# One hybrid layer: sparse attention, state-space scan and MLP

A Trainium2 kernel in raw Bass, and a series of changes to it. Each change is traced through the code, then its result is given.

The kernel runs one layer over 256 tokens with hand-placed semaphores on five engine queues. The sync engine streams weight chunks; the scalar and vector engines split each into high and low parts in a ring of four slots, `LEAD` slots ahead of the tensor engine. Attention heads, convolutions and scan groups run as hooks tied to slots of these chunks, and share the PSUM banks `TR`, `X6` and `X7`. Per-event counts such as `s_tr`, `s_tra` and `s_trd`, and per-stage counts such as `s_ex`, `s_xs` and `s_e3d`, order the engines. In the starting kernel, a drain raises each of those three stage counts to 1 before the attention loop.

## The inputs

The reference program's inputs, by name, type and shape:

~~~text
x: float32 [1, 256, 2048]
positions: int32 [1, 256]
norm_mix_w: float32 [1, 2048]
w_in: float32 [1, 2048, 19568]
cmp_pos_k: float32 [1, 32, 128]
cmp_pos_v: float32 [1, 32, 128]
cmp_k_w1: float32 [1, 4096, 128]
cmp_k_w2: float32 [1, 128, 128]
cmp_v_w1: float32 [1, 4096, 128]
cmp_v_w2: float32 [1, 128, 128]
conv_w: float32 [1, 4, 6144]
conv_b: float32 [1, 6144]
dt_bias: float32 [1, 64]
a_log: float32 [1, 64]
ssm_d: float32 [1, 64]
ssm_norm_w: float32 [1, 4096]
w_proj_nsa: float32 [1, 2048, 2048]
w_proj_ssm: float32 [1, 4096, 2048]
w_out: float32 [1, 2048, 2048]
norm_mlp_w: float32 [1, 2048]
w_up: float32 [1, 2048, 8192]
w_down: float32 [1, 8192, 2048]
norm_final_w: float32 [2048]
~~~

## The kernel

This version passes the check below. Parts that the changes do not touch are left out, as marked.

~~~python
from contextlib import ExitStack
import numpy as np
import concourse.bass as bass
from concourse import mybir
F32 = mybir.dt.float32
F32R = mybir.dt.float32r
BF16 = mybir.dt.bfloat16
I32 = mybir.dt.int32
ALU = mybir.AluOpType
ACT = mybir.ActivationFunctionType
AX = mybir.AxisListType
ds = bass.ds
P = 128
S = 256
D = 2048
HD = 128
NH = 16
NG = 4
CMP, STR = 32, 16
NCMP = (S - CMP) // STR + 1
SCALE = float(HD) ** -0.5
NEG = -1e30
TINY = 1e-30
EPS = 1e-6
SG = 8
SH = 64
DI = 4096
XBCW = DI + 2 * SG * P
NC = 512
KT = 16
RING = 4
LEAD = 3
# ... lines 33 to 38 left out
SMALL = 3 * NH + SH
CN1, CSN, CN2, CCB, CCW, CPK, CPV = 0, 16, 48, 64, 112, 304, 336
C_SMALL, C_KC, C_VC, C_KS, C_VS, C_KW, C_VW, C_AT = 0, 1, 2, 3, 4, 5, 6, 7
C_PA = C_AT + 16
# ... lines 43 to 47 left out
C_WO = C_PB2 + 4
C_MLP = C_WO + 4
C_END = C_MLP + 32
E_U, E_KC, E_VC, E_KS, E_KW, E_AT = 0, 4, 5, 6, 7, 8
PER_AT = 10
EQ, EBC = 0, 3
EPT = (1, 4, 6, 8)
EPV = (2, 5, 7, 9)
# ... lines 56 to 59 left out
E_WO = E_PB2 + 4
E_MLP = E_WO + 4
SL_S, SL_PT, SL_PV = (12, 17, 22, 25), (15, 22, 25, 28), (17, 24, 27, 30)
SL_Q, SL_BC = 10, 19
N_SMALL = 17
XA_X0 = C_PA
XA_UP = XA_X0 + 16
SS_WO = 2 + 2 * SG + 8
def build(nc, a, out):
    ctx = ExitStack()
    with ctx:
        def sb(name, shape, dt=F32, c=ctx):
            return c.enter_context(nc.sbuf_tensor(name, shape, dt))
        def sem(name):
            return ctx.enter_context(nc.semaphore(name))
        acc = [[ctx.enter_context(nc.psum_tensor(f"acc{i}{t}", [P, NC], F32)) for t in range(2)] for i in range(2)]
        TR = [ctx.enter_context(nc.psum_tensor(f"tr{b}", [P, NC], F32)) for b in range(2)]
        X6 = ctx.enter_context(nc.psum_tensor("x6", [P, NC], F32))
        X7 = ctx.enter_context(nc.psum_tensor("x7", [P, NC], F32))
# ... lines 79 to 85 left out
        GA = sb("GA", [P, 2, D])
        GB = sb("GB", [P, 2, D])
        BCT = sb("BCT", [P, KT, S])
        H = BCT[:, :, :].rearrange("p a b -> p (a b)").rearrange("p (t n) -> p t n", t=2)
        XR = sb("XR", [P, 2, NC])
        Y = sb("Y", [P, 2, NC])
        COLS = sb("COLS", [P, 368])
# ... lines 93 to 98 left out
        DT = sb("DT", [P, 2, SH])
        DA = sb("DA", [P, 2, SH])
        ACS = sb("ACS", [P, 2, SH])
        DST = sb("DST", [P, SH])
        EA1 = sb("EA1", [P, SH])
        DBC = sb("DBC", [P, SH])
        GR = sb("GR", [P, NH, 6])
        CWs = sb("CWs", [P, 5, 4])
        SS = sb("SS", [P, 16])
        SS2 = sb("SS2", [P, 2, 4])
        VV = sb("VV", [P, 4])
        RS = sb("RS", [P, 4])
# ... lines 111 to 199 left out
        def split_lo(dve, C, j):
# ... lines 201 to 203 left out
            dve.tensor_tensor(lo[:, sl, :, 0:n], raw[:, sl, :, 0:n], hi[:, sl, :, 0:n].bitcast(F32),
                              ALU.subtract).then_inc(s_lo, 1)
        def slots(eng, split, C, n, hooks, last=False):
            for s in range(n):
                g = s + LEAD
                if not (last and g >= n):
                    split(eng, C + g // 8, g % 8)
                for h in hooks.get(s, ()):
                    h()
        def mm_chunk(pe, C, par, Lh, Ll, hooks, s0=0, need=None, n=NC):
            if not (isinstance(C, int) and C < 2):
                pe.wait_ge(s_acc, C - 1)
            for j in range(8):
                sl = j % RING
                for (se, v) in (need or {}).get(j, ()):
                    pe.wait_ge(se, v)
                pe.wait_ge(s_lo, 8 * C + j + 1)
                for kk in range(2):
                    k = 2 * j + kk
                    for t in range(2):
                        o = acc[par][t][:, 0:n]
                        xh, xl = Lh[:, k, t * P:(t + 1) * P], Ll[:, k, t * P:(t + 1) * P]
                        wh, wl = hi[:, sl, kk, 0:n], lo[:, sl, kk, 0:n]
                        pe.matmul(o, xh, wh, start=(k == 0), stop=False)
                        pe.matmul(o, xh, wl, start=False, stop=False)
                        x = pe.matmul(o, xl, wh, start=False, stop=(k == KT - 1))
                x.then_inc(s_mm, 1)
                for h in hooks.get(s0 + j, ()):
                    h()
        def pe_event(pe, e, ready=()):
            if not (isinstance(e, int) and e == 0):
                pe.wait_ge(s_tra, 2 * e)
                pe.wait_ge(s_trd, e)
            for (se, v) in ready:
                pe.wait_ge(se, v)
        def pe_turn(pe, e, src, ready=(), banks=None, sm=None):
            if banks is None:
                pe_event(pe, e, ready)
            else:
                for (se, v) in ready:
                    pe.wait_ge(se, v)
            for b in range(2):
                for ct in (2 * b, 2 * b + 1):
                    for t in range(2):
                        x = pe.transpose((banks or TR)[b][:, (ct % 2) * S + t * P:(ct % 2) * S + (t + 1) * P],
                                         src[:, t, ct * P:(ct + 1) * P], identf[:, :])
                x.then_inc(sm or s_tr, 1)
        def act_split_t(act, e, Lh, k0, wc=None, banks=None, sm=None, done=None):
            for b in range(2):
                act.wait_ge(sm or s_tr, 2 * e + b + 1)
                for c in range(2):
                    ct = 2 * b + c
                    o = Lh[:, k0 + ct, :] if isinstance(k0, int) else Lh[:, ds(k0 + ct, 1), :]
                    src = (banks or TR)[b][:, c * S:(c + 1) * S]
                    if not isinstance(k0, int):
                        src = src.unsqueeze(1)
                    x = act.activation(o, src, ACT.Copy, scale=wc[:, ct:ct + 1] if wc is not None else 1.0)
                x.then_inc(done or s_tra, 1)
        def dve_split_t(dve, e, Lh, Ll, k0, wc=None, banks=None, sa=None, done=None):
            for b in range(2):
                dve.wait_ge(sa or s_tra, 2 * e + b + 1)
                for c in range(2):
                    ct = 2 * b + c
                    dyn = not isinstance(k0, int)
                    o = Ll[:, ds(k0 + ct, 1), :] if dyn else Ll[:, k0 + ct, :]
                    h = Lh[:, ds(k0 + ct, 1), :] if dyn else Lh[:, k0 + ct, :]
# ... lines 270 to 277 left out
        XCT = sb("XCT", [P, 8, S])
        XC = XCT[:, 0:4, :]
        TH = XCT[:, 4:8, :]
        XP = XCT[:, :, :].rearrange("p a s -> p (a s)")[:, 0:CMP * NG * NCMP].rearrange(
# ... lines 282 to 289 left out
        NAT = view(4 * P, "p (n c) -> p n c", n=4)
        zz = view(P)
        KV = view(NG * S, "p (g s) -> p g s", g=NG)
        HT = view(NG * NCMP)
        HS = view(NG * NCMP)
        KCN = view(2 * HD, "p (n d) -> p n d", n=2)[0:NG * NCMP, :, :]
        W2 = view(2 * HD, "p (n d) -> p n d", n=2)
        ROWS = view(3 * SH, "p (n h) -> p n h", n=3)
        SM = view(2 * SMALL, "p (t n) -> p t n", t=2)
        TM = view(10 * SH, "p (n t h) -> p n t h", n=5, t=2)
        ANG = view(3 * SH, "p (n h) -> p n h", n=3)
        KK = view(3 * SH, "p (n h) -> p n h", n=3)
        RR = Y[:, 0, 0:6 * SH].rearrange("p (f n h) -> p f n h", f=2, n=3)
        def QT(r0, r1):
            t, b = r0 // 2, r0 % 2
            return GB[:, t, D - NC + b * S:D - NC + (b + r1 - r0) * S]
        def V_(t, b):
            return V3[:, 2 * t + b, :] if t + b < 2 else GA[:, 1, D - NC:D]
        VCB = GA[0:NCMP, 0, D - NC:D].rearrange("p (g d) -> p g d", g=NG)
        flat_y = Y[:, :, :].rearrange("p t n -> p (t n)")
        PTS = flat_y[:, 0:768].rearrange("p (n q) -> p n q", n=2)
        PTC = flat_y[0:NCMP, 768:1024].rearrange("p (n q) -> p n q", n=2)
        pre = ExitStack()
        TAB = sb("TAB", [P, 2, 3, P], c=pre)
        KT_ = sb("KT", [P, 2, NG, S], c=pre)
        V3 = sb("V", [P, 3, NC], c=pre)
        PB = sb("PB", [P, 768], c=pre)
        VSs = sb("VSs", [P, 2, 2, HD], c=pre)
        KCT = sb("KCT", [P, NG, NCMP], c=pre)
        VCs = sb("VCs", [NCMP, HD], c=pre)
        MX = sb("MX", [P, 6], c=pre)
        NM = sb("NM", [P, 6], c=pre)
        SUM = sb("SUM", [P, 6], c=pre)
        SCB = sb("SCB", [P, 2, NCMP], c=pre)
        EC = sb("EC", [P, 2, NCMP], c=pre)
        PC = sb("PC", [P, 2, NCMP], c=pre)
        CM1 = sb("CM1", [P, 2, NCMP], c=pre)
        CNEG = sb("CNEG", [P, 2, NCMP], c=pre)
        POSI = sb("POSI", [P, 3], I32, c=pre)
        POS = sb("POS", [P, 3], c=pre)
        pre.close()
        post = ExitStack()
        XTOK = sb("XTOK", [P, 2, NC], c=post)
        XDT = sb("XDT", [P, 2, NC], c=post)
        XDS = sb("XDS", [P, NC], c=post)
# ... lines 335 to 338 left out
        W = sb("W", [P, 4, NC], c=post)
        ZT = sb("ZT", [P, 2, NC], c=post)
        post.close()
        flat_th = TH.rearrange("p a s -> p (a s)")
        CBB = flat_th[:, 0:3 * P].rearrange("p (n l) -> p n l", n=3)
        ST = flat_th[:, NC:2 * NC]
        XD = XTOK
        ZR = XR
        block = ctx.enter_context(nc.Block())
        def heads4(x):
            return x.rearrange("p (h d) -> p h d", h=4)
        def heads8(x):
            return x.rearrange("p (h d) -> p h d", h=8)
# ... lines 352 to 355 left out
        def _(sp):
            for t in range(2):
                sp.dma_start(GA[:, t, :], x_rows[:, t, :]).then_inc(s_x, 16)
            w_na = a["w_proj_nsa"].rearrange("(k p) c -> p k c", p=P)
            w_ss = a["w_proj_ssm"].rearrange("(k p) c -> p k c", p=P)
            w_ou = a["w_out"].rearrange("(k p) c -> p k c", p=P)
            w_up = a["w_up"].rearrange("(k p) c -> p k c", p=P)
            w_dn = a["w_down"].rearrange("(k p) c -> p k c", p=P)
            load_chunk(sp, C_SMALL, w_in, 0, 0, extra=[(w_in, NG0, 0, 3 * NH), (w_in, DT0, 3 * NH, SH)])
            for C, c0 in ((C_KC, KC0), (C_VC, VC0), (C_KS, KS0), (C_VS, VS0), (C_KW, KW0), (C_VW, VW0)):
                load_chunk(sp, C, w_in, 0, c0)
            with sp.Fori(0, NG) as i:
                for k, c0 in enumerate((0, XBC0 + DI, GATE0, GATE0 + D)):
                    load_chunk(sp, C_AT + 4 * i + k, w_in, 0, c0 + NC * i)
            with sp.Fori(0, 2) as i:
                for k in range(2):
                    load_chunk(sp, C_PA + 2 * i + k, w_na, 0, 2 * NC * i + NC * k)
            load_chunk(sp, C_X0, w_in, 0, XBC0)
            load_chunk(sp, C_X0 + 1, w_in, 0, Z0)
            with sp.Fori(0, 4) as i:
                load_chunk(sp, C_L1 + 2 * i, w_in, 0, XBC0 + NC + NC * i)
                load_chunk(sp, C_L1 + 2 * i + 1, w_in, 0, Z0 + NC + NC * i)
            with sp.Fori(0, 2) as i:
                for k in range(2):
                    load_chunk(sp, C_PB1 + 2 * i + k, w_ss, 0, 2 * NC * i + NC * k)
            with sp.Fori(0, 3) as i:
                load_chunk(sp, C_L2 + 2 * i, w_in, 0, XBC0 + 5 * NC + NC * i)
                load_chunk(sp, C_L2 + 2 * i + 1, w_in, 0, Z0 + 5 * NC + NC * i)
            for n in range(4):
                load_chunk(sp, C_PB2 + n, w_ss, KT, NC * n)
            for n in range(4):
                load_chunk(sp, C_WO + n, w_ou, 0, NC * n)
            with sp.Fori(0, 4) as i:
                for k in range(4):
                    load_chunk(sp, C_MLP + 8 * i + k, w_up, 0, D * i + NC * k)
                for k in range(4):
                    load_chunk(sp, C_MLP + 8 * i + 4 + k, w_dn, KT * i, NC * k)
            for t in range(2):
                sp.wait_ge(s_fin, t + 1)
                sp.dma_start(out_rows[:, t, :], GB[:, t, :]).then_inc(s_out, 16)
            sp.wait_ge(s_out, 32)
        @block.gpsimd
        def _(pool):
# ... lines 399 to 441 left out
            def stage_conv(tile):
                taps = COLS[:, CCW:CCW + 192].rearrange("p (i t) -> p i t", i=4)
                pool.tensor_copy(CWs[:, 0:4, :], taps[:, :, ds(tile, 4)]).then_inc(s_cw, 1)
                pool.tensor_copy(CWs[:, 4, :], COLS[:, ds(tile + CCB, 4)]).then_inc(s_cw, 1)
# ... lines 446 to 450 left out
                pool.wait_ge(s_tr, 2 * e)
                pool.wait_ge(s_tra, 2 * e)
                pool.wait_ge(s_trd, e)
                for kt in range(2):
                    for b in range(2):
                        pool.tensor_copy(VSs[:, kt, b, :], V_(kt, b)[:, ds(HD * i, HD)]).then_inc(s_stage, 1)
                pool.tensor_copy(VCs[:, :].unsqueeze(1), VCB[:, ds(i, 1), :]).then_inc(s_stage, 1)
                stage_conv(32 + 4 * i)
            def stage_scan(g):
                pool.wait_ge(s_e3d, g + 1)
                pool.tensor_copy(BTg[:, :].unsqueeze(1), BCT[:, ds(g, 1), :]).then_inc(s_pg, 1)
                pool.tensor_copy(CTg[:, :].unsqueeze(1), BCT[:, ds(g + 8, 1), :]).then_inc(s_pg, 1)
                pool.tensor_copy(dAg[:, :, :], DA[:, :, ds(8 * g, 8)]).then_inc(s_pg, 1)
                pool.tensor_copy(NWs[:, :], COLS[:, ds(4 * g + CSN, 4)]).then_inc(s_pg, 1)
            def skip_term(g, e):
                pool.wait_ge(s_trd, e + 1)
                for t in range(2):
                    pool.tensor_tensor(heads8(XD[:, t, :]), heads8(XTOK[:, t, :]),
                                       DBC[:, ds(8 * g, 8)].unsqueeze(2).broadcast_to([P, 8, SH]),
                                       ALU.mult).then_inc(s_xdd, 1)
            def rsqrt(n, o, i_):
                pool.wait_ge(s_v, n)
                pool.tensor_tensor(o, i_, mhalf[:, 0:2], ALU.pow).then_inc(s_pow, 1)
# ... lines 474 to 477 left out
            def scan_iteration(i, t, e):
                stage_scan(t - 1)
                pool.wait_ge(s_trd, e)
                stage_conv(4 * t)
                rsqrt(1 + t, RS[:, 0:2], VV[:, 0:2])
                skip_term(t, e + 1)
# ... lines 484 to 497 left out
        def _(pe):
# ... lines 499 to 503 left out
            for n in range(4):
                pe_turn(pe, E_U + n, GB[:, :, NC * n:NC * (n + 1)], [(s_u, n + 1)])
            mm_chunk(pe, C_SMALL, 0, LAh, LAl, {}, n=SMALL, need={2 * n: [(s_trd, n + 1)] for n in range(4)})
            def cumsum():
                pe.wait_ge(s_dts, 2)
# ... lines 509 to 528 left out
            def compress_v2():
# ... lines 530 to 534 left out
                x.then_inc(s_hid, 1)
            mm_chunk(pe, C_KC, 1, LAh, LAl, {5: [cumsum]})
            mm_chunk(pe, C_VC, 0, LAh, LAl, {2: [lambda: pe_turn(pe, E_KC, XR, [(s_acc, C_KC + 1)])],
                                             6: [lambda: compress(0)]})
            mm_chunk(pe, C_KS, 1, LAh, LAl, {0: [compress_k2],
                                             2: [lambda: pe_turn(pe, E_VC, XR, [(s_acc, C_VC + 1)])],
                                             4: [compress_k3], 6: [lambda: compress(1)]})
            mm_chunk(pe, C_VS, 0, LAh, LAl, {0: [compress_v2],
                                             2: [lambda: pe_turn(pe, E_KS, Y, [(s_rope, 1)])]})
            mm_chunk(pe, C_KW, 1, LAh, LAl, {})
            mm_chunk(pe, C_VW, 0, LAh, LAl, {2: [lambda: pe_turn(pe, E_KW, Y, [(s_rope, 2)])]})
            def scores(i, r, e):
                n = 4 * i + r
                pe.wait_ge(s_tra, 2 * e + 2)
                pe.wait_ge(s_trd, e + 1)
                pe.wait_ge(s_stage, 5 * i + 5)
                pe.wait_ge(s_ex, n + 1)
                q0, q1 = QT(r, r + 1)[:, 0:P], QT(r, r + 1)[:, P:S]
                for b in range(2):
                    pe.matmul(X6[:, b * S + P:b * S + S], identb[:, :], maskq[:, :], start=(b == 0), stop=False,
                              skip_group_check=True)
                for b in range(2):
                    pe.matmul(X6[:, b * S:(b + 1) * S], q1, KT_[:, b, ds(i, 1), :].rearrange("p o s -> p (o s)"), start=False, stop=(b == 1),
                              skip_group_check=True)
                pe.matmul(X7[:, 0:S].rearrange("p (b k) -> p b k", b=2), identb[:, :],
                          maskq[:, :].unsqueeze(1).broadcast_to([P, 2, P]), start=True, stop=False, skip_group_check=True)
# ... lines 561 to 566 left out
            def turn_probs(i, r, e):
                pe_event(pe, e, [(s_p, 4 * i + r + 1)])
                for b in range(2):
                    pe.transpose(TR[b][:, 0:P], PB[:, 512 + P * b:512 + P * (b + 1)], identf[:, :])
# ... lines 571 to 573 left out
            def values(i, r, e):
                pe_event(pe, e)
                for b in range(2):
                    pe.matmul(TR[0][:, 0:S], VSs[:, 0, b, :], PTS[:, b, 0:S], start=(b == 0), stop=False,
# ... lines 578 to 583 left out
            with pe.Fori(0, NG) as i:
                C, e = C_AT + 4 * i, E_AT + PER_AT * i
                hooks = {SL_Q: [lambda: pe_turn(pe, e + EQ, Y, [(s_rope, i + 3)])],
                         SL_BC: [lambda: pe_turn(pe, e + EBC, XR, [(s_acc, C + 2)])]}
                for r in range(4):
                    hooks.setdefault(SL_PV[r], []).append(lambda r=r: values(i, r, e + EPV[r]))
                for r in range(4):
                    hooks.setdefault(SL_PT[r], []).append(lambda r=r: turn_probs(i, r, e + EPT[r]))
                for r in range(4):
                    hooks.setdefault(SL_S[r], []).append(lambda r=r: scores(i, r, e))
                for k in range(4):
                    mm_chunk(pe, C + k, (C_AT + k) % 2, LAh, LAl,
                             {s - 8 * k: v for s, v in hooks.items() if s // 8 == k})
            with pe.Fori(0, 2) as i:
                for k in range(2):
                    mm_chunk(pe, C_PA + 2 * i + k, (C_PA + k) % 2, LBh, LBl, {}, need={7: [(s_trd, E_X0)]})
            def scan_cb(g):
                pe.wait_ge(s_pg, 4 * g + 4)
                pe.wait_ge(s_e3d, g + 1)
                pe.transpose(X7[:, 2 * P:3 * P], BTg[:, 0:P], identf[:, :])
                for c in range(2):
                    x = pe.matmul(X7[:, c * P:(c + 1) * P], BTg[:, c * P:(c + 1) * P], CTg[:, c * P:(c + 1) * P],
                                  start=True, stop=True)
                x.then_inc(s_cb, 1)
            def scan_decay(g, b):
                c, hb = b // 2, b % 2
                if b:
                    pe.wait_ge(s_sub, 4 * g + b)
                pe.matmul(X6[:, :].rearrange("p (h l) -> p h l", h=4), identb[:, :],
                          maskt[:, :].unsqueeze(1).broadcast_to([P, 4, P]), start=True, stop=False, skip_group_check=True)
                for h in range(4):
                    x = pe.matmul(X6[:, h * P:(h + 1) * P], dAg[:, c, 4 * hb + h:4 * hb + h + 1].broadcast_to([P, P]),
                                  tri[:, :], start=False, stop=(h == 3), skip_group_check=True)
                x.then_inc(s_dk, 1)
            def scan_state(g):
                pe.wait_ge(s_cbc, g + 1)
                pe.wait_ge(s_xd, g + 1)
                pe.matmul(X7[:, :], CBB[:, 2, :], XDS[:, :], start=True, stop=True).then_inc(s_st, 1)
# ... lines 622 to 626 left out
            def scan_y0(g):
                pe.wait_ge(s_stc, g + 1)
                pe.wait_ge(s_w, 4 * g + 2)
                scan_y(0).then_inc(s_y0, 1)
            def scan_y1(g):
                pe.wait_ge(s_y0d, g + 1)
                pe.wait_ge(s_w, 4 * g + 4)
                pe.matmul(X6[:, :], CTg[:, P:S], ST[:, :], start=True, stop=True)
                scan_y(1).then_inc(s_ey, 1)
            def scan_turn_y(g):
                pe_turn(pe, None, Y, [(s_yn, g + 1)], banks=(X6, X7), sm=s_e3)
            def scan_hooks(g):
                return {0: [lambda: scan_cb(g), lambda: scan_decay(g, 0)], 2: [lambda: scan_decay(g, 1)],
                        3: [lambda: scan_state(g)], 4: [lambda: scan_decay(g, 2)], 5: [lambda: scan_y0(g)],
                        6: [lambda: scan_decay(g, 3)], 8: [lambda: scan_y1(g)], 12: [lambda: scan_turn_y(g)]}
            def turn_back(e, m):
                pe_event(pe, e, [(s_xs, m + 2)])
                for t in range(2):
                    for ct in range(4):
                        x = pe.transpose(TR[t][:, ct * P:(ct + 1) * P], XC[:, ct, t * P:(t + 1) * P], identf[:, :])
                    x.then_inc(s_tr, 1)
            def scan_iteration(C, par, e, m, g=None):
                hooks = scan_hooks(g) if g is not None else {}
                hooks[9] = [lambda: pe_turn(pe, e, XR, [(s_acc, C + 1)])]
                hooks[13] = [lambda: turn_back(e + 1, m)]
                for k in range(2):
                    mm_chunk(pe, C + k, (par + k) % 2, LAh, LAl, {s - 8 * k: v for s, v in hooks.items() if s // 8 == k})
            scan_iteration(C_X0, C_X0 % 2, E_X0, 4)
            with pe.Fori(0, 4) as i:
                scan_iteration(C_L1 + 2 * i, C_L1 % 2, E_L1 + 2 * i, 5 + i, i)
            with pe.Fori(0, 2) as i:
                for k in range(2):
                    mm_chunk(pe, C_PB1 + 2 * i + k, (C_PB1 + k) % 2, LBh, LBl, {}, need={0: [(s_e3d, 5)]})
            with pe.Fori(0, 3) as i:
                scan_iteration(C_L2 + 2 * i, C_L2 % 2, E_L2 + 2 * i, 9 + i, i + 4)
            for s, v in scan_hooks(7).items():
                for h in v:
                    h()
            for n in range(4):
                hooks = {2: [lambda: pe_turn(pe, E_PB2 + n - 1, Y, [(s_mg, n)])]} if n else {}
                mm_chunk(pe, C_PB2 + n, (C_PB2 + n) % 2, LBh, LBl, hooks, need={6: [(s_e3d, 9)]})
            for n in range(4):
                hooks = ({2: [lambda: pe_turn(pe, E_WO + n - 1, H[:, :, NC * (n - 1):NC * n], [(s_acc, C_WO + n)])]} if n
                         else {2: [lambda: pe_turn(pe, E_PB2 + 3, Y, [(s_mg, 4)])]})
                mm_chunk(pe, C_WO + n, (C_WO + n) % 2, LAh, LAl, hooks, need={6: [(s_trd, E_PB2 + 4)]})
            pe_turn(pe, E_WO + 3, H[:, :, 3 * NC:4 * NC], [(s_acc, C_WO + 4)])
            with pe.Fori(0, 4) as i:
                C, e = C_MLP + 8 * i, E_MLP + 4 * i
                for k in range(4):
                    hooks = {2: [lambda: pe_turn(pe, e + k - 1, Y, [(s_ff, 4 * i + k)])]} if k else {}
                    mm_chunk(pe, C + k, (C_MLP + k) % 2, LBh, LBl, hooks, need={6: [(s_trd, E_MLP)]})
                for k in range(4):
                    hooks = {} if k else {2: [lambda: pe_turn(pe, e + 3, Y, [(s_ff, 4 * i + 4)])]}
                    mm_chunk(pe, C + 4 + k, (C_MLP + k) % 2, LAh, LAl, hooks, need={6: [(s_trd, e + 4)]})
        @block.scalar
        def _(act):
            def take(C, par, o, n=NC, func=ACT.Copy, scale=1.0):
                act.wait_ge(s_mm, 8 * C + 8)
                act.activation(o, acc[par][0][:, 0:n], func, scale=scale).then_inc(s_xa, 1)
            def copy_t(e, o):
                act.wait_ge(s_tr, 2 * e + 1)
                act.activation(o, TR[0][:, :].rearrange("p (a s) -> p a s", a=2), ACT.Copy).then_inc(s_tra, 2)
            for t in range(2):
                act.wait_ge(s_x, 32)
                act.activation(GB[:, t, :], GA[:, t, :], ACT.Square, accum_out=SS[:, t:t + 1]).then_inc(s_ss, 1)
            for j in range(LEAD):
                split_hi(act, C_SMALL, j)
# ... lines 694 to 714 left out
            def hidden(n, cnt):
                act.wait_ge(s_hid, cnt)
                act.activation(HT[:, :], X7[:, 0:NG * NCMP], ACT.Tanh, scale=0.5).then_inc(s_hta, 1)
# ... lines 718 to 728 left out
            def exps(n):
                act.wait_ge(s_nm, n + 1)
                for k in range(4):
# ... lines 732 to 734 left out
                    act.activation(o, src, ACT.Exp, scale=SCALE, bias=NM[:, k:k + 1], accum_out=SUM[:, k:k + 1])
                act.activation(EC[:, :, :], SCB[:, :, :], ACT.Exp).then_inc(s_ex, 1)
            def copy_probs(e):
                act.wait_ge(s_tr, 2 * e + 1)
                act.activation(PTS[:, 0, :], TR[0][:, 0:384], ACT.Copy).then_inc(s_tra, 1)
                act.activation(PTC[:, 0, :], TR[0][0:NCMP, 384:512], ACT.Copy).then_inc(s_tra, 1)
            def head_out(h, e):
                act.wait_ge(s_tr, 2 * e + 2)
                act.activation(LBh[:, ds(h, 1), :], TR[0][:, 0:S].unsqueeze(1), ACT.Copy).then_inc(s_tra, 2)
            def conv(e, m):
                act.wait_ge(s_cw, 2 * m + 2)
                act.wait_ge(s_xs, m + 1)
                for b in range(2):
                    act.wait_ge(s_tr, 2 * e + b + 1)
                    for c in range(2):
                        ct = 2 * b + c
                        x = act.activation(XC[:, ct, :], TR[b][:, c * S:(c + 1) * S], ACT.Identity,
                                           scale=CWs[:, 3, ct:ct + 1], bias=CWs[:, 4, ct:ct + 1])
                    x.then_inc(s_tra, 1)
            def conv_tanh(e, m):
                act.wait_ge(s_trd, e + 1)
                act.activation(TH[:, :, :], XC[:, :, :], ACT.Tanh).then_inc(s_ct, 1)
            def gate(C, par, G, c0):
                take(C, par, G[:, 0, ds(c0, NC)], func=ACT.Tanh, scale=0.5)
                act.wait_ge(s_acc, C + 1)
                act.activation(G[:, 1, ds(c0, NC)], G[:, 1, ds(c0, NC)], ACT.Tanh, scale=0.5).then_inc(s_gt, 1)
            act.drain().then_inc(s_ex, 1)
            with act.Fori(0, NG) as i:
                C, e = C_AT + 4 * i, E_AT + PER_AT * i
                hk = {7: [lambda: take(C, C_AT % 2, XR[:, 0, :])],
                      SL_Q: [lambda: copy_t(e + EQ, QT(0, 2).rearrange("p (a s) -> p a s", a=2))],
                      15: [lambda: take(C + 1, (C_AT + 1) % 2, XR[:, 0, :])],
                      SL_BC: [lambda: conv(e + EBC, i)],
                      SL_BC + 2: [lambda: conv_tanh(e + EBC, i)],
                      23: [lambda: gate(C + 2, C_AT % 2, GA, NC * i)],
                      31: [lambda: gate(C + 3, (C_AT + 1) % 2, GB, NC * i)]}
# ... lines 771 to 787 left out
            def scan_exp(g, b):
                act.wait_ge(s_sub, 4 * g + b + 1)
                act.activation(W[:, b, :], W[:, b, :], ACT.Exp).then_inc(s_dx, 1)
            def scan_state(g):
                act.wait_ge(s_st, g + 1)
                act.activation(ST[:, :], X7[:, :], ACT.Copy).then_inc(s_stc, 1)
            def scan_squares(g):
                act.wait_ge(s_yg, g + 1)
                for t in range(2):
                    act.activation(W[:, t, :], Y[:, t, :], ACT.Square, accum_out=SS[:, t:t + 1]).then_inc(s_ss, 1)
            def scan_hooks(g, k0):
                return {0: [lambda: scan_exp(g, 0)], 2: [lambda: scan_exp(g, 1)], 3: [lambda: scan_state(g)],
                        4: [lambda: scan_exp(g, 2)], 6: [lambda: scan_exp(g, 3)], 9: [lambda: scan_squares(g)],
                        12: [lambda: act_split_t(act, g, LBh, k0, NWs, banks=(X6, X7), sm=s_e3, done=s_e3a)]}
            def scan_iteration(C, par, e, m, g=None, k0=None):
                hk = scan_hooks(g, k0) if g is not None else {}
                hk[7] = [lambda: take(C, par, XR[:, 0, :])]
                hk[9] = hk.get(9, []) + [lambda: conv(e, m)]
                hk[11] = [lambda: conv_tanh(e, m)]
                hk[13] = [lambda: token_rows(e + 1)]
                hk[15] = [lambda: take_z(C + 1, (par + 1) % 2, m)]
                slots(act, split_hi, C, 16, hk)
# ... lines 810 to 812 left out
            with act.Fori(0, 2) as i:
                slots(act, split_hi, C_PB1 + 2 * i, 16, {})
            with act.Fori(0, 3) as i:
                scan_iteration(C_L2 + 2 * i, C_L2 % 2, E_L2 + 2 * i, 9 + i, i + 4, 4 * i)
# ... lines 817 to 819 left out
            for n in range(4):
                slots(act, split_hi, C_PB2 + n, 8, {2: [lambda: act_split_t(act, E_PB2 + n - 1, LAh, 4 * n - 4)]} if n else {})
            def residual_squares(n):
                act.wait_ge(s_acc, C_WO + n + 1)
                for t in range(2):
                    act.activation(XC[:, 2 * t:2 * t + 2, :].rearrange("p a s -> p (a s)"), H[:, t, NC * n:NC * (n + 1)],
                                   ACT.Square, accum_out=SS2[:, t, n:n + 1]).then_inc(s_ss, 1)
            for n in range(4):
                w = COLS[:, CN2 + 4 * n - 4:CN2 + 4 * n]
                slots(act, split_hi, C_WO + n, 8,
                      {2: [lambda: act_split_t(act, E_WO + n - 1, LBh, 4 * n - 4, w) if n else
                           act_split_t(act, E_PB2 + 3, LAh, 12)], 7: [lambda: residual_squares(n)]})
            act_split_t(act, E_WO + 3, LBh, 12, COLS[:, CN2 + 12:CN2 + 16])
            act.wait_ge(s_pow, 10)
            def mlp(i, last=False):
                C, e = C_MLP + 8 * i, E_MLP + 4 * i
                hk = {}
                for k in range(4):
                    hk[8 * k + 7] = [lambda k=k: take(C + k, (C_MLP + k) % 2, XR[:, 0, :], func=ACT.Relu, scale=RS[:, 2:3])]
                    hk[8 * k + 10] = [lambda k=k: act_split_t(act, e + k, LAh, 4 * k)]
                slots(act, split_hi, C, 64, hk, last)
            with act.Fori(0, 3) as i:
                mlp(i)
            mlp(3, last=True)
            act.wait_ge(s_acc, C_END)
            for t in range(2):
                act.activation(LAl[:, 8 * t:8 * t + 8, :].rearrange("p a s -> p (a s)"), H[:, t, :], ACT.Square,
                               accum_out=SS[:, t:t + 1]).then_inc(s_ss, 1)
        @block.vector
        def _(dve):
            def take(C, par, o, xa, n=NC):
                dve.wait_ge(s_xa, xa)
                dve.tensor_copy(o, acc[par][1][:, 0:n]).then_inc(s_acc, 1)
            def copy_t(e, o):
                dve.wait_ge(s_tr, 2 * e + 2)
                dve.tensor_copy(o, TR[1][:, :].rearrange("p (a s) -> p a s", a=2)).then_inc(s_trd, 1)
            def rope():
                def hv(x):
                    return x.rearrange("p t (h d) -> p t h d", h=4)
# ... lines 859 to 883 left out
            for n in range(4):
                dve_split_t(dve, E_U + n, LAh, LAl, 4 * n, COLS[:, CN1 + 4 * n:CN1 + 4 * n + 4])
            dve.wait_ge(s_small, 16 * N_SMALL)
            dve.tensor_copy(POS[:, :], POSI[:, :])
# ... lines 888 to 959 left out
            def hidden(n):
                dve.wait_ge(s_hta, n + 1)
                dve.scalar_tensor_tensor(HS[:, :], HT[:, :], 1.0, X7[:, 0:NG * NCMP], ALU.add, ALU.mult).then_inc(s_hs, 1)
# ... lines 963 to 979 left out
            def take_rope(C, par, xa):
                take(C, par, XR[:, 1, :], xa)
                dve.drain()
                rope()
# ... lines 984 to 999 left out
                dve.tensor_tensor(SCB[:, :, :], X7[:, S:S + 2 * NCMP].rearrange("p (t j) -> p t j", t=2), CNEG[:, :, :], ALU.add)
                dve.drain()
                dve.tensor_reduce(MX[:, 4:6], SCB[:, :, :], AX.X, ALU.max)
                dve.drain()
                dve.tensor_scalar(NM[:, :], MX[:, :], -SCALE, None, ALU.mult)
                dve.drain()
                dve.scalar_tensor_tensor(SCB[:, :, :], SCB[:, :, :], SCALE, NM[:, 4:6].unsqueeze(2).broadcast_to([P, 2, NCMP]),
                                         ALU.mult, ALU.add).then_inc(s_nm, 1)
            def scale_probs(n):
                dve.wait_ge(s_ex, n + 2)
                dve.tensor_tensor(EC[:, :, :], EC[:, :, :], CM1[:, :, :], ALU.mult)
                dve.drain()
                dve.tensor_reduce(SUM[:, 4:6], EC[:, :, :], AX.X, ALU.add)
                dve.drain()
                dve.tensor_scalar(SUM[:, :], SUM[:, :], TINY, None, ALU.max)
                dve.drain()
                dve.reciprocal(SUM[:, :], SUM[:, :])
                dve.drain()
                dve.tensor_tensor(SUM[:, :].unsqueeze(1), SUM[:, :].unsqueeze(1), GR[:, ds(n, 1), :], ALU.mult)
                dve.drain()
                for k in range(4):
                    b = k % 2
                    v = PB[:, S * b:S * (b + 1)] if k < 2 else PB[:, 512 + P * b:512 + P * (b + 1)]
                    dve.tensor_scalar(v, v, SUM[:, k:k + 1], None, ALU.mult)
                dve.tensor_tensor(PC[:, :, :], EC[:, :, :], SUM[:, 4:6].unsqueeze(2).broadcast_to([P, 2, NCMP]), ALU.mult)
                dve.drain().then_inc(s_p, 1)
# ... lines 1026 to 1030 left out
            def head_out(h, e):
                dve.wait_ge(s_tra, 2 * e + 2)
                dve.tensor_tensor(LBl[:, ds(h, 1), :], TR[0][:, 0:S].unsqueeze(1), LBh[:, ds(h, 1), :].bitcast(F32),
                                  ALU.subtract).then_inc(s_trd, 1)
            def conv(e):
                for b in range(2):
                    dve.wait_ge(s_tra, 2 * e + b + 1)
                    for k in (1, 2, 3):
                        for c in range(2):
                            ct = 2 * b + c
                            x = dve.scalar_tensor_tensor(XC[:, ct, k:S], TR[b][:, c * S:(c + 1) * S - k], CWs[:, 3 - k, ct:ct + 1],
                                                         XC[:, ct, k:S], ALU.mult, ALU.add)
                        x = dve.drain()
                x.then_inc(s_trd, 1)
            def conv_out(m, o):
                dve.wait_ge(s_ct, m + 1)
                dve.scalar_tensor_tensor(o, TH[:, :, :], 1.0, XC[:, :, :], ALU.add, ALU.mult).then_inc(s_xs, 1)
            def gate(C, par, G, c0, n):
                take(C, par, G[:, 1, ds(c0, NC)], C + 1)
                dve.wait_ge(s_gt, n + 1)
                dve.tensor_scalar(G[:, :, ds(c0, NC)], G[:, :, ds(c0, NC)], 0.5, 0.5, ALU.mult, ALU.add)
            dve.drain().then_inc(s_xs, 1)
            dve.drain().then_inc(s_e3d, 1)
            with dve.Fori(0, NG) as i:
                C, e = C_AT + 4 * i, E_AT + PER_AT * i
                hk = {7: [lambda: take_rope(C, C_AT % 2, C + 1)],
                      SL_Q: [lambda: copy_t(e + EQ, QT(2, 4).rearrange("p (a s) -> p a s", a=2))],
                      15: [lambda: take(C + 1, (C_AT + 1) % 2, XR[:, 1, :], C + 2)],
                      SL_BC + 1: [lambda: conv(e + EBC)],
                      SL_BC + 2: [lambda: conv_out(i, BCT[:, ds(4 * i, 4), :])],
                      23: [lambda: gate(C + 2, C_AT % 2, GA, NC * i, 2 * i)],
                      31: [lambda: gate(C + 3, (C_AT + 1) % 2, GB, NC * i, 2 * i + 1)]}
# ... lines 1063 to 1075 left out
            with dve.Fori(0, 2) as i:
                C = C_PA + 2 * i
# ... lines 1078 to 1094 left out
            def scan_y0(g):
                dve.wait_ge(s_y0, g + 1)
                dve.wait_ge(s_xdd, 2 * g + 2)
                dve.tensor_tensor(Y[:, 0, :], X7[:, :], XD[:, 0, :], ALU.add).then_inc(s_y0d, 1)
            def scan_y1(g):
                dve.wait_ge(s_ey, g + 1)
                dve.tensor_tensor(heads8(XDS[:, :]), heads8(X6[:, :]),
                                  EA1[:, ds(8 * g, 8)].unsqueeze(2).broadcast_to([P, 8, SH]), ALU.mult)
                dve.tensor_tensor(Y[:, 1, :], X7[:, :], XD[:, 1, :], ALU.add)
                dve.drain()
                dve.tensor_tensor(Y[:, 1, :], Y[:, 1, :], XDS[:, :], ALU.add)
                dve.drain()
                dve.scalar_tensor_tensor(Y[:, :, :], Y[:, :, :], 0.5, ZT[:, :, :], ALU.mult, ALU.mult).then_inc(s_yg, 1)
# ... lines 1108 to 1115 left out
            def scan_hooks(g, k0):
                return {0: [lambda: scan_first(g)], 1: [lambda: scan_w(g, 0)], 2: [lambda: scan_sub(g, 1)],
                        3: [lambda: scan_w(g, 1)], 4: [lambda: scan_sub(g, 2)], 5: [lambda: scan_w(g, 2), lambda: scan_y0(g)],
                        6: [lambda: scan_sub(g, 3)], 7: [lambda: scan_w(g, 3)], 8: [lambda: scan_y1(g)],
                        10: [lambda: scan_var(g)], 11: [lambda: scan_norm(g)],
                        13: [lambda: dve_split_t(dve, g, LBh, LBl, k0, NWs, banks=(X6, X7), sa=s_e3a, done=s_e3d)]}
            def scan_inputs(t, e):
                dve.wait_ge(s_tra, 2 * e + 2)
# ... lines 1124 to 1130 left out
            def scan_iteration(C, par, e, m, xa, t, g=None, k0=None):
                hk = scan_hooks(g, k0) if g is not None else {}
                hk[7] = hk.get(7, []) + [lambda: take(C, par, XR[:, 1, :], xa + 1)]
                hk[10] = hk.get(10, []) + [lambda: conv(e)]
                hk[12] = [lambda: conv_out(m, XC[:, :, :])]
                hk[13] = [lambda: scan_inputs(t, e + 1)] + hk.get(13, [])
                hk[15] = [lambda: take(C + 1, (par + 1) % 2, ZR[:, 1, :], xa + 2)]
                slots(dve, split_lo, C, 16, hk)
# ... lines 1139 to 1148 left out
            with dve.Fori(0, 2) as i:
                C = C_PB1 + 2 * i
                slots(dve, split_lo, C, 16, {7: [lambda: add_gated(C, C_PB1 % 2, ds(2 * NC * i, NC), None)],
                                             15: [lambda: add_gated(C + 1, (C_PB1 + 1) % 2, ds(2 * NC * i + NC, NC), None)]})
            with dve.Fori(0, 3) as i:
                scan_iteration(C_L2 + 2 * i, C_L2 % 2, E_L2 + 2 * i, 9 + i, XA_X0 + 10 + 2 * i, i + 5, i + 4, 4 * i)
# ... lines 1155 to 1157 left out
            for n in range(4):
                hk = {2: [lambda: dve_split_t(dve, E_PB2 + n - 1, LAh, LAl, 4 * n - 4)]} if n else {}
                hk[7] = [lambda: add_gated(C_PB2 + n, (C_PB2 + n) % 2, slice(NC * n, NC * n + NC), Y[:, :, :]).then_inc(s_mg, 1)]
                slots(dve, split_lo, C_PB2 + n, 8, hk)
            def add_residual(C, par, n):
                dve.wait_ge(s_mm, 8 * C + 8)
# ... lines 1164 to 1167 left out
            for n in range(4):
                w = COLS[:, CN2 + 4 * n - 4:CN2 + 4 * n]
                slots(dve, split_lo, C_WO + n, 8,
                      {2: [lambda: dve_split_t(dve, E_WO + n - 1, LBh, LBl, 4 * n - 4, w) if n else
                           dve_split_t(dve, E_PB2 + 3, LAh, LAl, 12)],
                       7: [lambda: add_residual(C_WO + n, (C_WO + n) % 2, n)]})
            dve_split_t(dve, E_WO + 3, LBh, LBl, 12, COLS[:, CN2 + 12:CN2 + 16])
            dve.wait_ge(s_ss, SS_WO)
            dve.tensor_reduce(SS[:, 0:2], SS2[:, :, :], AX.X, ALU.add)
# ... lines 1177 to 1184 left out
            def mlp(i, last=False):
                C, e = C_MLP + 8 * i, E_MLP + 4 * i
                hk = {}
                for k in range(4):
                    hk[8 * k + 7] = [lambda k=k: mlp_rows(C + k, (C_MLP + k) % 2, XA_UP + 4 * i + k + 1)]
                    hk[8 * k + 10] = [lambda k=k: dve_split_t(dve, e + k, LAh, LAl, 4 * k)]
                    hk[8 * k + 39] = [lambda k=k: add_residual(C + 4 + k, (C_MLP + k) % 2, k)]
                slots(dve, split_lo, C, 64, hk, last)
# ... lines 1193 to 1201 left out
_INS = ["x", "positions", "norm_mix_w", "w_in", "cmp_pos_k", "cmp_pos_v", "cmp_k_w1", "cmp_k_w2", "cmp_v_w1",
        "cmp_v_w2", "conv_w", "conv_b", "dt_bias", "a_log", "ssm_d", "ssm_norm_w", "w_proj_nsa", "w_proj_ssm",
        "w_out", "norm_mlp_w", "w_up", "w_down", "norm_final_w"]
_WHOLE = ("x", "positions", "norm_final_w")
def kernel(**inputs):
# ... lines 1207 to 1210 left out
    for name in _INS:
        v = np.ascontiguousarray(inputs[name])
        if name not in _WHOLE:
            v = v[0]
        arrays[name] = v
        args[name] = nc.dram_tensor(name, v.shape, mybir.dt.from_np(v.dtype), kind="ExternalInput").ap()
    inv = (np.float32(10000.0) ** (-np.arange(0, HD, 2, dtype=np.float32) / np.float32(HD))).astype(np.float32)
    arrays["inv_freq"] = inv
    args["inv_freq"] = nc.dram_tensor("inv_freq", inv.shape, F32, kind="ExternalInput").ap()
    out = nc.dram_tensor("out", (1, S, D), F32, kind="ExternalOutput").ap()
# ... lines 1221 to 1224 left out
~~~

## The check

Each version is built for the chip and then run in the instruction-level simulator with its race detector on. The run must end, and the outputs must be finite and agree with the reference within bounds. A version can fail by a data race (a PSUM bank conflict among them), a semaphore race, a deadlock, NaN or inf, wrong values, a read of memory that it has not written, or a refusal by the build. The simulator fills memory that was never written with NaN and refuses most reads of bytes that still belong to an earlier tile.

## Change 1, to the kernel above

~~~diff
--- before.py
+++ after.py
@@ -457,7 +457,10 @@
                 pool.tensor_copy(VCs[:, :].unsqueeze(1), VCB[:, ds(i, 1), :]).then_inc(s_stage, 1)
                 stage_conv(32 + 4 * i)
             def stage_scan(g):
-                pool.wait_ge(s_e3d, g + 1)
+                if not (isinstance(g, int) and g == 0):
+                    pool.wait_ge(s_ey, g)
+                    pool.wait_ge(s_e3a, 2 * g)
+                    pool.wait_ge(s_e3d, g)
                 pool.tensor_copy(BTg[:, :].unsqueeze(1), BCT[:, ds(g, 1), :]).then_inc(s_pg, 1)
                 pool.tensor_copy(CTg[:, :].unsqueeze(1), BCT[:, ds(g + 8, 1), :]).then_inc(s_pg, 1)
                 pool.tensor_copy(dAg[:, :, :], DA[:, :, ds(8 * g, 8)]).then_inc(s_pg, 1)
@@ -548,7 +551,7 @@
                 pe.wait_ge(s_tra, 2 * e + 2)
                 pe.wait_ge(s_trd, e + 1)
                 pe.wait_ge(s_stage, 5 * i + 5)
-                pe.wait_ge(s_ex, n + 1)
+                pe.wait_ge(s_ex, n)
                 q0, q1 = QT(r, r + 1)[:, 0:P], QT(r, r + 1)[:, P:S]
                 for b in range(2):
                     pe.matmul(X6[:, b * S + P:b * S + S], identb[:, :], maskq[:, :], start=(b == 0), stop=False,
@@ -599,7 +602,8 @@
                     mm_chunk(pe, C_PA + 2 * i + k, (C_PA + k) % 2, LBh, LBl, {}, need={7: [(s_trd, E_X0)]})
             def scan_cb(g):
                 pe.wait_ge(s_pg, 4 * g + 4)
-                pe.wait_ge(s_e3d, g + 1)
+                if not (isinstance(g, int) and g == 0):
+                    pe.wait_ge(s_e3d, g)
                 pe.transpose(X7[:, 2 * P:3 * P], BTg[:, 0:P], identf[:, :])
                 for c in range(2):
                     x = pe.matmul(X7[:, c * P:(c + 1) * P], BTg[:, c * P:(c + 1) * P], CTg[:, c * P:(c + 1) * P],
@@ -640,7 +644,7 @@
                         3: [lambda: scan_state(g)], 4: [lambda: scan_decay(g, 2)], 5: [lambda: scan_y0(g)],
                         6: [lambda: scan_decay(g, 3)], 8: [lambda: scan_y1(g)], 12: [lambda: scan_turn_y(g)]}
             def turn_back(e, m):
-                pe_event(pe, e, [(s_xs, m + 2)])
+                pe_event(pe, e, [(s_xs, m + 1)])
                 for t in range(2):
                     for ct in range(4):
                         x = pe.transpose(TR[t][:, ct * P:(ct + 1) * P], XC[:, ct, t * P:(t + 1) * P], identf[:, :])
@@ -656,7 +660,7 @@
                 scan_iteration(C_L1 + 2 * i, C_L1 % 2, E_L1 + 2 * i, 5 + i, i)
             with pe.Fori(0, 2) as i:
                 for k in range(2):
-                    mm_chunk(pe, C_PB1 + 2 * i + k, (C_PB1 + k) % 2, LBh, LBl, {}, need={0: [(s_e3d, 5)]})
+                    mm_chunk(pe, C_PB1 + 2 * i + k, (C_PB1 + k) % 2, LBh, LBl, {}, need={0: [(s_e3d, 4)]})
             with pe.Fori(0, 3) as i:
                 scan_iteration(C_L2 + 2 * i, C_L2 % 2, E_L2 + 2 * i, 9 + i, i + 4)
             for s, v in scan_hooks(7).items():
@@ -664,7 +668,7 @@
                     h()
             for n in range(4):
                 hooks = {2: [lambda: pe_turn(pe, E_PB2 + n - 1, Y, [(s_mg, n)])]} if n else {}
-                mm_chunk(pe, C_PB2 + n, (C_PB2 + n) % 2, LBh, LBl, hooks, need={6: [(s_e3d, 9)]})
+                mm_chunk(pe, C_PB2 + n, (C_PB2 + n) % 2, LBh, LBl, hooks, need={6: [(s_e3d, 8)]})
             for n in range(4):
                 hooks = ({2: [lambda: pe_turn(pe, E_WO + n - 1, H[:, :, NC * (n - 1):NC * n], [(s_acc, C_WO + n)])]} if n
                          else {2: [lambda: pe_turn(pe, E_PB2 + 3, Y, [(s_mg, 4)])]})
@@ -743,7 +747,7 @@
                 act.activation(LBh[:, ds(h, 1), :], TR[0][:, 0:S].unsqueeze(1), ACT.Copy).then_inc(s_tra, 2)
             def conv(e, m):
                 act.wait_ge(s_cw, 2 * m + 2)
-                act.wait_ge(s_xs, m + 1)
+                act.wait_ge(s_xs, m)
                 for b in range(2):
                     act.wait_ge(s_tr, 2 * e + b + 1)
                     for c in range(2):
@@ -758,7 +762,6 @@
                 take(C, par, G[:, 0, ds(c0, NC)], func=ACT.Tanh, scale=0.5)
                 act.wait_ge(s_acc, C + 1)
                 act.activation(G[:, 1, ds(c0, NC)], G[:, 1, ds(c0, NC)], ACT.Tanh, scale=0.5).then_inc(s_gt, 1)
-            act.drain().then_inc(s_ex, 1)
             with act.Fori(0, NG) as i:
                 C, e = C_AT + 4 * i, E_AT + PER_AT * i
                 hk = {7: [lambda: take(C, C_AT % 2, XR[:, 0, :])],
@@ -843,7 +846,7 @@
             mlp(3, last=True)
             act.wait_ge(s_acc, C_END)
             for t in range(2):
-                act.activation(LAl[:, 8 * t:8 * t + 8, :].rearrange("p a s -> p (a s)"), H[:, t, :], ACT.Square,
+                act.activation(LAl[:, 0:8, :].rearrange("p a s -> p (a s)"), H[:, t, :], ACT.Square,
                                accum_out=SS[:, t:t + 1]).then_inc(s_ss, 1)
         @block.vector
         def _(dve):
@@ -1006,7 +1009,7 @@
                 dve.scalar_tensor_tensor(SCB[:, :, :], SCB[:, :, :], SCALE, NM[:, 4:6].unsqueeze(2).broadcast_to([P, 2, NCMP]),
                                          ALU.mult, ALU.add).then_inc(s_nm, 1)
             def scale_probs(n):
-                dve.wait_ge(s_ex, n + 2)
+                dve.wait_ge(s_ex, n + 1)
                 dve.tensor_tensor(EC[:, :, :], EC[:, :, :], CM1[:, :, :], ALU.mult)
                 dve.drain()
                 dve.tensor_reduce(SUM[:, 4:6], EC[:, :, :], AX.X, ALU.add)
@@ -1049,8 +1052,6 @@
                 take(C, par, G[:, 1, ds(c0, NC)], C + 1)
                 dve.wait_ge(s_gt, n + 1)
                 dve.tensor_scalar(G[:, :, ds(c0, NC)], G[:, :, ds(c0, NC)], 0.5, 0.5, ALU.mult, ALU.add)
-            dve.drain().then_inc(s_xs, 1)
-            dve.drain().then_inc(s_e3d, 1)
             with dve.Fori(0, NG) as i:
                 C, e = C_AT + 4 * i, E_AT + PER_AT * i
                 hk = {7: [lambda: take_rope(C, C_AT % 2, C + 1)],
~~~

The change drops the drain-made first increments of `s_ex`, `s_xs` and `s_e3d`, lowers waits on them, adds `s_ey` and `s_e3a` waits to `stage_scan`, and sends both final `Square` outputs to `LAl[:, 0:8, :]`. Two things are to be checked: whether every wait on the three semaphores still names the event it needs, and whether the two writes of `LAl[:, 0:8, :]` are safely ordered.

`exps(n)` now brings `s_ex` to n + 1; `scores` waits for `n`, `scale_probs` for `n + 1`. `conv_out` brings `s_xs` to m + 1, against `m` in `conv` and `m + 1` in `turn_back`. The split of group g brings `s_e3d` to g + 1, against `g` in `scan_cb` and `stage_scan`, and 4 and 8 in the `need` lists. `s_ey` at g and `s_e3a` at 2g name group g − 1's last matmul and its two scalar banks. Every wait names its event.

Each final `Square` writes 2048 elements, 8 × 256, of `LAl[:, 0:8, :]`. `act.wait_ge(s_acc, C_END)` stands once, before the loop; t = 1 follows t = 0 directly. The Trainium skill's ScalarE page says back-to-back ACTIVATEs overlap by about 93 ns, so the second starts before the first has ended, over the same bytes. The sums go to separate columns, `SS[:, t:t + 1]`, so neither sum depends on the order of the two writes. The writes themselves are still unordered: a data race on `LAl`.

Verdict: it fails with a data race.

Result: the version failed with a data race.

~~~text
RaceCondition: Single-core race (core 0)
WRITE(LAl) without proper synchronization with prior op WRITE(LAl) which is Activation instruction #1202, but this WRITE is only synchronized with Activation instructions through #1201.
Prior Instruction I-9798 : ACT Activation wait:S[chunk_evacuated]>=87 out=[dt.float32r@LAl_set:[[4096, 128], [1, 2048]], dt.float32@SS_set:[[16, 128], [1, 1]]] in=[dt.float32@BCT_set:[[4096, 128], [1, 2048]], 0, 1, 0] func=ActivationFunctionType.Square  update:S[squares_summed]++1
Current Instruction I-9799 : ACT Activation out=[dt.float32r@LAl_set:[[4096, 128], [1, 2048]], dt.float32@SS_set+1:[[16, 128], [1, 1]]] in=[dt.float32@BCT_set+2048:[[4096, 128], [1, 2048]], 0, 1, 0] func=ActivationFunctionType.Square  update:S[squares_summed]++1
~~~

## Change 2, to the kernel above

~~~diff
--- before.py
+++ after.py
@@ -548,7 +548,7 @@
                 pe.wait_ge(s_tra, 2 * e + 2)
                 pe.wait_ge(s_trd, e + 1)
                 pe.wait_ge(s_stage, 5 * i + 5)
-                pe.wait_ge(s_ex, n + 1)
+                pe.wait_ge(s_ex, n)
                 q0, q1 = QT(r, r + 1)[:, 0:P], QT(r, r + 1)[:, P:S]
                 for b in range(2):
                     pe.matmul(X6[:, b * S + P:b * S + S], identb[:, :], maskq[:, :], start=(b == 0), stop=False,
@@ -599,7 +599,8 @@
                     mm_chunk(pe, C_PA + 2 * i + k, (C_PA + k) % 2, LBh, LBl, {}, need={7: [(s_trd, E_X0)]})
             def scan_cb(g):
                 pe.wait_ge(s_pg, 4 * g + 4)
-                pe.wait_ge(s_e3d, g + 1)
+                if not (isinstance(g, int) and g == 0):
+                    pe.wait_ge(s_e3d, g)
                 pe.transpose(X7[:, 2 * P:3 * P], BTg[:, 0:P], identf[:, :])
                 for c in range(2):
                     x = pe.matmul(X7[:, c * P:(c + 1) * P], BTg[:, c * P:(c + 1) * P], CTg[:, c * P:(c + 1) * P],
~~~

The change lowers by one the `s_ex` wait in `scores` and the `s_e3d` wait in `scan_cb`, and skips the latter for a literal zero. Two things are to be checked: whether `scores` overwrites `X6` and `X7` only after the previous head's readers have finished, and whether `scan_cb` overwrites `X7` only after the previous group's `dve_split_t` has read it.

The drain gives 1 and `exps(n - 1)` brings `s_ex` to n + 1, so a wait for `n` is met one head earlier. On the tensor engine `turn_probs` stands in slots 15, 22, 25, 28 and `scores` in 12, 17, 22, 25, with `SL_PT` hooks appended before `SL_S` hooks. Each `scores(n)` after the first thus follows `turn_probs` of head n − 1, which waits for `s_p` at n. `scale_probs(n - 1)` makes that count after waiting for `s_ex` at n + 1, so the readers are done. For n = 0, `s_tra` at 18 and `s_trd` at 9 name slot 10's `copy_t` hooks, queued behind all pre-loop readers in strict FIFO queues (the Trainium skill's PSUM page).

`scan_cb(g)` still opens with `pe.wait_ge(s_pg, 4 * g + 4)`. `stage_scan(g)` supplies the last four counts, behind `pool.wait_ge(s_e3d, g + 1)`: the drain's 1 plus g splits. `dve_split_t` of group g − 1 has therefore ended before `X7` is overwritten.

Verdict: it passes the check.

Result: the version passed the check.

## Change 3, to the kernel above

~~~diff
--- before.py
+++ after.py
@@ -640,7 +640,7 @@
                         3: [lambda: scan_state(g)], 4: [lambda: scan_decay(g, 2)], 5: [lambda: scan_y0(g)],
                         6: [lambda: scan_decay(g, 3)], 8: [lambda: scan_y1(g)], 12: [lambda: scan_turn_y(g)]}
             def turn_back(e, m):
-                pe_event(pe, e, [(s_xs, m + 2)])
+                pe_event(pe, e, [(s_xs, m + 1)])
                 for t in range(2):
                     for ct in range(4):
                         x = pe.transpose(TR[t][:, ct * P:(ct + 1) * P], XC[:, ct, t * P:(t + 1) * P], identf[:, :])
~~~

The change lowers by one the `s_xs` wait that `turn_back` passes to `pe_event`, leaving the increments of `s_xs` as they are. Two things are to be checked: whether the same iteration's `conv_out` has written `XC` before `turn_back` transposes it, and whether the `s_tra` and `s_trd` waits in `pe_event` cover the earlier reads of `TR` before it is overwritten.

`dve.drain().then_inc(s_xs, 1)` gives 1 and each `conv_out` adds 1, so `conv_out` for m brings `s_xs` to m + 2. The new wait for `m + 1` is met by `conv_out` for m − 1. In `scan_iteration(C_X0, C_X0 % 2, E_X0, 4)` it asks for 5, which the drain and the attention loop's four `conv_out` already made. `turn_back` stands in slot 13, where `s_lo` needs the split of vector slot 10, because `LEAD` is 3. `conv_out(m, XC[:, :, :])` stands in slot 12, behind `s_ct`. The eight transposes can read `XC` before or while it is rewritten.

`pe_event` gets `e + 1` and waits for `s_tra` at 2(e + 1) and `s_trd` at e + 1. The last of these come from the scalar and vector `conv`, after their reads of `TR`, so `TR` is free. The same counts are met once the taps are added, before the tanh. The transposes' read of `XC` and the write by `conv_out` are unordered: a data race.

Verdict: it fails with a data race.

Result: the version failed with a data race.

~~~text
RaceCondition: Single-core race (core 0)
WRITE(XCT) without proper synchronization with prior op READ(XCT) which is PE instruction #3325, but this WRITE is only synchronized with PE instructions through #3300.
Prior Instruction I-4135 :  PE Matmult wait:S[conv_output_ready]>=5 out=[dt.float32@tr0_set:[[512, 128], [1, 128]]] in=[dt.float32@identf_set:[[128, 128], [1, 128]], dt.float32@XCT_set:[[2048, 128], [1, 128]]] start_tensor_calc=True stop_tensor_calc=True is_transpose=True tile_size=(128, 128) tile_position=(0, 0) 
[cut]
~~~

## Change 4, to the kernel above

~~~diff
--- before.py
+++ after.py
@@ -548,7 +548,7 @@
                 pe.wait_ge(s_tra, 2 * e + 2)
                 pe.wait_ge(s_trd, e + 1)
                 pe.wait_ge(s_stage, 5 * i + 5)
-                pe.wait_ge(s_ex, n + 1)
+                pe.wait_ge(s_ex, n)
                 q0, q1 = QT(r, r + 1)[:, 0:P], QT(r, r + 1)[:, P:S]
                 for b in range(2):
                     pe.matmul(X6[:, b * S + P:b * S + S], identb[:, :], maskq[:, :], start=(b == 0), stop=False,
~~~

The change lowers by one the `s_ex` wait in `scores`, leaving the drain's first increment and the `s_ex` wait in `scale_probs` as they are. Two things are to be checked: whether the `s_p` wait in `turn_probs` orders each later `scores` after the previous `exps` has read `X6` and `X7`, and whether the first `scores` follows all earlier readers of those banks.

The drain gives `s_ex` 1 and `exps(n - 1)` brings it to n + 1, so a wait for `n` is met before that head's `exps`. The tensor engine's hooks are appended `SL_PV`, `SL_PT`, `SL_S`: `turn_probs` for r = 0, 1, 2 in slots 15, 22, 25 precedes `scores` for r = 1, 2, 3 in slots 17, 22, 25, and slot 28 precedes the next trip's slot 12. `turn_probs` of head n − 1 waits for `s_p` at n, made by the drain closing `scale_probs(n - 1)`, which waited for `s_ex` at (n − 1) + 2. So `exps(n - 1)` has ended, and before it the vector reads behind `s_nm`.

For n = 0, `scores` waits for `s_tra` at 18 and `s_trd` at 9, e being 8. Slot 10's two `copy_t` hooks make these. The vector one follows the `dve.drain()` of `take_rope` in slot 7; the scalar one stands behind all pre-loop readers in a queue that the Trainium skill's PSUM page calls strict FIFO. Both banks have been read.

Verdict: it passes the check.

Result: the version passed the check.
